# A change to a kernel

A Trainium2 kernel in raw Bass. Each change is traced through the code before it is run; then its result is given, and at the end why.

## The inputs

From the reference program:

~~~python
D_MODEL = 2048
BATCH = 1
SEQ = 256
DEPTH = 1
MIX_WIDTH = D_MODEL
HEAD_DIM = 128
DELTA_WIDTH = MIX_WIDTH // 2
N_DELTA_HEADS = DELTA_WIDTH // HEAD_DIM
DILATED_WIDTH = MIX_WIDTH - DELTA_WIDTH
N_DILATED_HEADS = DILATED_WIDTH // HEAD_DIM
DILATION_PAIRS = ((128, 1), (512, 4), (2048, 16))
N_BRANCH = 3
ATTN_BLOCK = 128
DELTA_CHUNK = 64
SHORT_CONV_WIDTH = 5
FFN_CONV_WIDTH = 3
D_FF = 5632
ROPE_THETA = 500000.0
ROT_DIM = HEAD_DIM // 4
NORM_EPS = 1e-6
NEG_INF = -1e30
PROJ_WIDTH = 4 * DELTA_WIDTH + 4 * N_DELTA_HEADS + 3 * N_BRANCH * DILATED_WIDTH
CTX_LEN = 256
GRID_W = 64
W_BRANCH = D_MODEL // 2
NA_HEADS = 16
NA_HEAD_DIM = W_BRANCH // NA_HEADS
NA_WIN_H = 8
NA_WIN_W = 16
POOL_WINDOWS = (2, 4, 8, 16)
POOL_GROUPS = len(POOL_WINDOWS)
POOL_GROUP_DIM = W_BRANCH // POOL_GROUPS
RWKV_HEAD_DIM = 64
RWKV_HEADS = W_BRANCH // RWKV_HEAD_DIM
RWKV_LORA = 64
RMS_EPS = 1e-6
LNX_EPS = 64e-5
NEG_INF_2 = -1e30
D_IN = int(sum(IN_SIZES))
def setup_inputs(seed=0):
    out = dict(first_inputs(seed))
    for name, value in second_inputs(seed + 1).items():
        if name != "x":
            out[name + "_2"] = value
    return out
def setup_inputs(seed=0):
    import zlib
    import numpy as np
    out = dict(_drawn_inputs(seed))
    spreads = {}
    factors = {'norm_mix_w': 3.861,
     'delta_norm_w': 6.03,
     'norm_ffn_w': 3.936,
     'norm_final_w': 2.72,
     'norm_g_2': 3.874,
     'b_mod_2': 3.989,
     'na_rpb_2': 200.0,
     'pool_scale_2': 17.894,
     'rw_w2_2': 8.0,
     'rw_k_k_2': 38.0,
     'rw_k_a_2': 4.713,
     'rw_lnx_g_2': 64.0,
     'rw_lnx_b_2': 200.0}
    for name, (base, spread) in spreads.items():
        noise = np.random.default_rng([zlib.crc32(name.encode()), seed]).standard_normal(out[name].shape)
        drawn = base * np.exp(spread * noise) if base else spread * noise
        out[name] = jnp.asarray(drawn.astype(out[name].dtype))
    for name, factor in factors.items():
        out[name] = (out[name] * factor).astype(out[name].dtype)
    return out
~~~

## The kernel

This version passes the check below. Parts that the changes do not touch are left out, as marked.

~~~python
import concourse.bass as bass
from concourse import mybir
import numpy as np
F32 = mybir.dt.float32
FR = mybir.dt.float32r
I32 = mybir.dt.int32
ACT = mybir.ActivationFunctionType
ALU = mybir.AluOpType
AX = mybir.AxisListType
P = 128
D = 2048
KT = D // P
T = 256
TT = T // P
HEADS = 8
DFF = 5632
FT = DFF // P
CHUNK = 64
EPS = 1e-6
# ... lines 20 to 22 left out
GRID, WIN = 64, 16
DECAY = -float(np.exp(-0.5))
LNX_EPS = 64e-5
WT = 8
class Chain:
    def __init__(self, eng, sem):
        self.eng, self.sem, self.n, self.it, self.per = eng, sem, 0, None, 0
    def enter(self, it, per):
        self.it, self.per, self.base = it, per, self.n
# ... lines 32 to 34 left out
        self.it = None
# ... lines 36 to 48 left out
def at(p, add=0, div=1, mul=1):
    k, it, per = p
# ... lines 51 to 86 left out
    at_, out = 0, {}
# ... lines 88 to 100 left out
        lo, hi = np.maximum(t - win // 2, 0), np.minimum(t + win // 2, T)
# ... lines 102 to 113 left out
def program(nc, a, out):
    base = -(-nc.sbuf_base // 64) * 64
    sems, mem = {}, {}
    def S(name):
        if name not in sems:
            sems[name] = nc.alloc_semaphore(name)
        return sems[name]
    def place(name, kb, shape, dtype=F32):
        mem[name] = nc.alloc_sbuf_tensor_at(name, shape, dtype, offset=base + int(kb * 1024))
        return mem[name]
# ... lines 124 to 129 left out
    consts = place("consts", 80, [P, ncc])
    small = place("small", 87.3125, [P, 1100])
    C = lambda name, j=0, n=P: consts[:, cc[name][0] + j * n:cc[name][0] + (j + 1) * n]
# ... lines 133 to 136 left out
    g_mix, g_ffn, g_fin = smalls(0, 16), smalls(16, 16), smalls(32, 16)
# ... lines 138 to 141 left out
    CUR = 470
# ... lines 143 to 154 left out
    mixed = place("mixed", W0 + 16, [P, KT, T])
# ... lines 156 to 158 left out
    qkv = place("qkv", D0 + 12.25, [P, 12, T])
    Oacc = place("Oacc", D0 + 12.25 + 8, [P, 4, T])
# ... lines 161 to 171 left out
    sq = place("sq", I0, [P, KT, T])
    dinv = (NT, N_, A_, AT, B2, B2T, A4, XT, M_)
    PS = nc.alloc_psum_tensor("banks", [P, 8, 512], F32)
    banks = [PS[:, i, :] for i in range(8)]
    b4 = lambda i: banks[i][:, :].rearrange("p (m c) -> p m c", m=4)
# ... lines 177 to 183 stand in the diff
        n += per * trips
    total = n
    def act_split(act, p, w=KT * P):
# ... lines 187 to 190 left out
    def dve_split(dve, p, w=KT * P):
        s = p[0] % 2
        dve.wait_ge(S("panel_hi"), at(p, 1, 1, 4))
        nc.vector.tensor_tensor(w_lo[:, s, 0:w], ring[:, s, 0:w], w_hi[:, s, 0:w].bitcast(F32),
                                ALU.subtract).then_inc(S("panel_split"), 1)
    def ahead(p, k=2):
# ... lines 197 to 209 stand in the diff
        last.then_inc(S("panel_used"), 1)
    def project2(pe, p, rhs, bank):
# ... lines 212 to 215 left out
        for k in range(KT):
            hi, lo = w_hi[:, s, k * P:(k + 1) * P], w_lo[:, s, k * P:(k + 1) * P]
# ... lines 218 to 223 left out
    pbank = lambda p, n=T: banks[6 + p[0] % 2][:, 0:n]
    bars = {}
    def barrier(eng):
        bars[id(eng)] = bars.get(id(eng), 0) + 1
        eng.drain().then_inc(S("phase_done"), 1)
# ... lines 229 to 251 stand in the diff
    def inv8(sg, k):
# ... lines 253 to 363 left out
    def inv_pool(pool, sg, buf):
# ... lines 365 to 368 left out
        for l in range(3):
            for h in range(2):
                if l:
# ... lines 372 to 379 stand in the diff
    def split_act(act, k, gain):
        nc.scalar.activation(x_hi[:, k, :], x[:, k, :], ACT.Copy, scale=gain[:, k:k + 1]).then_inc(S("xh_ready"), 1)
    def split_dve(dve, n, k, gain):
        dve.wait_ge(S("xh_ready"), n)
        nc.vector.scalar_tensor_tensor(x_lo[:, k, :], x[:, k, :], gain[:, k:k + 1], x_hi[:, k, :].bitcast(F32),
                                       ALU.mult, ALU.subtract).then_inc(S("xl_ready"), 1)
# ... lines 386 to 398 stand in the diff
                split_act(act, k, g_mix)
            if j == 1:
                act_split(act, (0, None, 0))
            if j == 3:
                act_split(act, (1, None, 0))
        for j in range(4):
            nc.scalar.activation(sq[:, 4 * j:4 * j + 4, :], x[:, 4 * j:4 * j + 4, :], ACT.Square).then_inc(S("sq_ready"), 1)
        root_act(act, 1, RS[0][:, :])
# ... lines 407 to 417 stand in the diff
        pe.wait_ge(S("panel_split"), at(p, 3))
        pe.wait_ge(S("proj_read"), at(p, 1))
        for k in range(KT):
            if k % 4 == 0:
                pe.wait_ge(S("xl_ready"), k + 4)
            hi, lo = w_hi[:, 0, k * P:(k + 1) * P], w_lo[:, 0, k * P:(k + 1) * P]
# ... lines 424 to 431 left out
            last = nc.tensor.matmul(banks[0][:, 0:T], C("ones"), sq[:, k, :], start=k == 0, stop=k == KT - 1)
# ... lines 433 to 468 left out
    def delta_pe(pe, it, fill):
        F = filler(fill)
        for k in range(16):
            p = (first[f"delta{it}"] + k, None, 0)
# ... lines 473 to 482 stand in the diff
                g = gcur[:, t, d, :]
                for k, m in enumerate((C("upto", d), C("before", 1 - d), C("chunk", 0), C("chunk", 1))):
# ... lines 485 to 497 left out
        for tau in range(2):
# ... lines 499 to 539 left out
            for d in range(2):
# ... lines 541 to 550 left out
# ... lines 551 to 560 stand in the diff
        return Sv[:, (0, 1, 2, 0)[2 * tau + c]]
    def delta_act(act, it, fill):
        F = filler(fill)
        for k in range(16):
            p = (first[f"delta{it}"] + k, None, 0)
            tick(act, act_split, p)
            if k < 12:
                act.wait_ge(S("convolved"), at((k + 1, it, 12)))
                nc.scalar.activation(qkv[:, k, :], qkv[:, k, :], ACT.Silu).then_inc(S("silued"), 1)
            else:
                act.wait_ge(S("proj_read"), at(p, 3))
# ... lines 572 to 584 stand in the diff
# ... lines 585 to 588 left out
        for tau in range(2):
# ... lines 590 to 596 left out
            for d in range(2):
                ti = delta_tile(d, tau)
                act.wait_ge(S("xt_ready"), at((tau * 2 + d + 1, it, 4)))
                for j in range(4):
                    last = nc.scalar.activation(Kt[:, d, j, :], ktok[:, ti, j, :], ACT.Copy,
                                                scale=esum[:, 1, ti, d, j:j + 1])
                last.then_inc(S("kt_ready"), 1)
            for c in range(2):
                F(1)
                for d in range(2):
# ... lines 607 to 612 left out
                    for j in range(4):
                        last = nc.scalar.activation(Vn[rows, d, j, :], b4(2 + d)[rows, j, :], ACT.Copy,
                                                    scale=bcur[rows, ti, d, j:j + 1])
                    last.then_inc(S("vnew_ready"), 1)
# ... lines 617 to 626 stand in the diff
# ... lines 627 to 630 left out
        for k in range(16):
            p = (first[f"delta{it}"] + k, None, 0)
            dve.wait_ge(S("panel_used"), at(p, 3))
            dst = raw[:, k, 2:2 + T] if k < 12 else zg[:, k - 12, :]
# ... lines 635 to 646 left out
        n1 = lambda k, per: at((k, it, per))
        i4 = lambda d: slice(it * 4 + d * 8, it * 4 + d * 8 + 4)
        for d in range(2):
            nc.vector.tensor_copy(gcur[:, :, d, :], gates_f[:, :, i4(d)])
            nc.vector.tensor_copy(bcur[:, :, d, :], beta[:, :, i4(d)])
# ... lines 652 to 664 stand in the diff
            z = slice(2 * j, 2 * j + 2)
            if j < 2:
                nc.vector.scalar_tensor_tensor(qkv[:, z, :], qkv[:, z, :], QSCALE, sq[:, r, :], ALU.mult, ALU.mult)
# ... lines 668 to 734 left out
# ... lines 735 to 747 stand in the diff
            F(1)
            last = nc.vector.tensor_tensor(sq[:, r, :], Oacc[:, 2 * j:2 * j + 2, :], sq[:, r, :], ALU.mult)
# ... lines 750 to 759 left out
                nc.gpsimd.tensor_tensor(NT[:, d], NT[:, d], bc(C("before", d)), ALU.mult).then_inc(S("nt_ready"), 1)
# ... lines 761 to 763 left out
    QK = [place(f"QK{u}", D0 + 6 + 6 * u, [P, 2 * NBR, T]) for u in range(2)]
    VC = [place(f"VC{u}", D0 + 18 + 3 * u, [P, NBR, T]) for u in range(2)]
# ... lines 766 to 808 left out
    EV = (place("EV0", 120, [P, 4, T]), place("EV2", D0 + 43, [P, 4, T]))
    cond_in = place("cond_in", 204.5, [P, 2 * KT])
    CC = place("CC", 204.75, [P, KT, 32])
    MOD = place("MOD", 207, [P, 3 * KT, 2])
# ... lines 813 to 815 left out
    LAST = HEADS - 1
# ... lines 817 to 926 left out
    mx_lo = place("mx_lo", D0 + 64.5, [P, KT, T], FR)
    sqw = place("sqw", D0, [P, 2, T])
# ... lines 929 to 935 stand in the diff
            s = p[0] % 2
            if k0 == 0:
                pe.wait_ge(S("panel_split"), at(p, 3))
                pe.wait_ge(S("proj_read"), at(p, 1))
            for k in range(k0, k1):
                hi, lo = w_hi[:, s, k * P:(k + 1) * P], w_lo[:, s, k * P:(k + 1) * P]
# ... lines 942 to 1041 left out
        wide = lambda ap: ap.rearrange("p (a t) -> p a t", a=1).to_broadcast([32, 2, T])
# ... lines 1043 to 1098 left out
    def add_pe(pe):
        for k in range(2, KT):
            p = (first["wout"] + k, None, 0)
            project(pe, p, lambda t: (mx_hi[:, t, :], mx_lo[:, t, :]), pbank(p))
# ... lines 1103 to 1119 stand in the diff
            p = (first["wout"] + k, None, 0)
            dve.wait_ge(S("panel_used"), at(p, 3))
            nc.vector.tensor_tensor(x[:, k, :], pbank(p), x[:, k, :], ALU.add).then_inc(S("proj_read"), 1)
# ... lines 1123 to 1133 left out
    def up_act(act):
# ... lines 1135 to 1137 left out
        for i in range(FT):
# ... lines 1139 to 1148 stand in the diff
        def product(i):
            dve.wait_ge(S("up_silu"), i + 1)
            dve.wait_ge(S("up_conv"), 2 * i + 2)
# ... lines 1152 to 1156 left out
        for i in range(FT):
            for g in range(2):
                p = (first["up"] + 2 * i + g, None, 0)
# ... lines 1160 to 1166 stand in the diff
                ch(nc.vector.scalar_tensor_tensor(fcv[:, b, g, :], fraw[:, b, g, 1:1 + T], w(1), fcv[:, b, g, :],
# ... lines 1168 to 1178 stand in the diff
            p = (first["down"] + k, None, 0)
# ... lines 1180 to 1185 stand in the diff
                pe.wait_ge(S("h_ready"), 1 + FT - 4)
            if c == 0 and kt >= FT - 4:
                pe.wait_ge(S("h_ready"), 1 + kt + 1)
            o = banks[6 + c % 2][:, 0:T]
            hi, lo = (w[:, s, (g % KT) * P:(g % KT + 1) * P] for w in (w_hi, w_lo))
# ... lines 1191 to 1195 left out
            if kt == FT - 1:
                if g % KT == KT - 1:
                    pe.wait_ge(S("panel_used"), at(p, 3))
# ... lines 1199 to 1208 stand in the diff
                dve.wait_ge(S("down_ready"), c + 1)
# ... lines 1210 to 1263 stand in the diff
    NVT = [place(f"NVT{u}", 174 + 2 * u, [P, 4, P]) for u in range(2)]
# ... lines 1265 to 1268 left out
    NCM = place("NCM", 202, [P, GRID])
    NSCALE = 64.0 ** -0.5
    def na_pe(pe, it):
# ... lines 1272 to 1301 left out
        for u in range(2):
            for k in range(4):
                p = (first["na"] + u * 4 + k, it, 8)
# ... lines 1305 to 1311 stand in the diff
                    if k == 1:
# ... lines 1313 to 1350 left out
    def na_dve(dve, ch, it):
# ... lines 1352 to 1376 left out
        for u in range(2):
# ... lines 1378 to 1383 stand in the diff
                        scaled(0)
# ... lines 1385 to 1468 left out
    spill_x = nc.dram_tensor("spill_x", [P, KT, T], F32, kind="Internal").ap()
# ... lines 1470 to 1502 left out
        for kt in range(WT):
# ... lines 1504 to 1521 left out
        for kt in range(WT):
# ... lines 1523 to 1556 left out
        for kt in range(WT):
# ... lines 1558 to 1571 left out
    def kv_pool(pool):
        for kt in range(WT):
# ... lines 1574 to 1581 left out
        pool.wait_ge(S("kv_stored"), 96 * WT)
    b_hi = place("b_hi", 164, [P, 3 * WT, T], FR)
    b_lo = place("b_lo", 140, [P, 3 * WT, T], FR)
# ... lines 1585 to 1591 stand in the diff
# ... lines 1592 to 1686 left out
        last = nc.vector.tensor_tensor(w_lo[:, s, c], ring[:, s, c], w_hi[:, s, c].bitcast(F32), ALU.subtract)
# ... lines 1688 to 1730 left out
# ... lines 1731 to 1740 stand in the diff
    SQy = place("SQy", 92, [P, 2, T])
    ELc = [s2(424 + 8 * k, 8).rearrange("p (m c) -> p m c", c=2) for k in range(2)]
    ct0 = cc["upto"][0]
    ctab = consts[:, ct0:ct0 + 8 * CHUNK]
# ... lines 1745 to 2026 left out
        def squares(it_):
            act.wait_ge(S("rw_dve"), vv("cent", it_))
            nc.scalar.activation(SQy[:, :, :], Y_[:, :, :], ACT.Square).then_inc(S("rw_act"), 1)
            aa.here("sq", it_)
# ... lines 2031 to 2335 left out
    def rw_pool(pool):
# ... lines 2337 to 2356 left out
        for g in range(NG):
# ... lines 2358 to 2364 left out
            if tau == 3:
                pool.wait_ge(S("rw_dve"), vv("bonus_in", it_))
                pool.dma_start(RA[:, :, :], vlat_d[2 * it_:2 * it_ + 2].rearrange("j p t -> p j t")).then_inc(S("vlat_loaded"), 16)
# ... lines 2368 to 2378 stand in the diff
            p = (first["tail"] + op, None, 0)
# ... lines 2380 to 2404 left out
    def tail_pool(pool):
# ... lines 2406 to 2408 left out
        for op in range(WT):
            if op == 2:
                pool.dma_start(x[:, :, :], spill_x).then_inc(S("spilled"), 16)
            if op >= 2:
                pool.wait_ge(S("merge_step"), op - 1)
# ... lines 2414 to 2440 stand in the diff
           "na": "w_na", "pool": "w_pool", "lora": "w_lora", "kv": "w_kv", "wout2": "w_out2"}
    @block.sync
    def _(sp):
        def load(p, panel, w=KT * P):
            s = p[0] % 2
            sp.wait_ge(S("panel_split"), at(p, 1))
# ... lines 2447 to 2452 stand in the diff
            if name == "gates":
# ... lines 2454 to 2483 left out
            elif trips == 1:
                for k in range(per):
                    load((first[name] + k, None, 0), a[src[name]][k, :, :])
            else:
# ... lines 2488 to 2497 stand in the diff
        dil_pe(pe, mix_pe(pe, 2))
        add_pe(pe)
        pe.wait_ge(S("xl_ready"), 2 * KT)
# ... lines 2501 to 2512 stand in the diff
        pe.wait_ge(S("tables_loaded"), 48)
        with pe.Fori(0, 4) as it:
# ... lines 2515 to 2518 left out
        barrier(pe)
        pe.wait_ge(S("whole_ready"), 4)
# ... lines 2521 to 2531 stand in the diff
# ... lines 2532 to 2534 left out
        for it in range(2):
# ... lines 2536 to 2539 left out
# ... lines 2540 to 2551 stand in the diff
        with act.Fori(0, 4) as it:
# ... lines 2553 to 2557 left out
# ... lines 2558 to 2567 stand in the diff
        dve.sem_inc(S("panel_split"), 2)
# ... lines 2569 to 2571 left out
        for it in range(2):
# ... lines 2573 to 2576 left out
# ... lines 2577 to 2597 stand in the diff
            ch.leave(4)
        barrier(dve)
# ... lines 2600 to 2608 left out
        barrier(dve)
# ... lines 2610 to 2621 stand in the diff
        for name in ("delta_done", "h_ready", "na_out", "pool_out", "nvt_ready", "npt_ready"):
            pool.sem_inc(S(name), 1)
        pool.dma_start(cond_in[:, :], a["cond"]).then_inc(S("side_loaded"), 16)
        pool.dma_start(pos_i[:, :], a["pos"]).then_inc(S("side_loaded"), 16)
# ... lines 2626 to 2644 stand in the diff
        with pool.Fori(0, 4) as it:
            pool_pool(pool, it)
        pool.wait_ge(S("spilled"), 16)
        barrier(pool)
        kv_pool(pool)
# ... lines 2650 to 2659 stand in the diff
# ... lines 2660 to 2687 left out
    small = [per_channel(i["norm_mix_w"][0]), per_channel(i["norm_ffn_w"][0]), per_channel(i["norm_final_w"]), cw,
             rows(np.concatenate([i["a_log_fwd"][0], i["a_log_bwd"][0]])),
             rows(np.concatenate([i["dt_bias_fwd"][0], i["dt_bias_bwd"][0]])),
             i["delta_norm_w"][0].reshape(P, 1), cf]
# ... lines 2692 to 2738 left out
~~~

## The check

Each version is built for the chip and then run in the instruction-level simulator with its race detector on. The run must end, and the outputs must be finite and agree with the reference within bounds. A version can fail by a data race, a semaphore race, a deadlock, NaN or inf, wrong values, a read of memory that it has not written, or a refusal by the build. The simulator fills memory that was never written with NaN and refuses most reads of bytes that still belong to an earlier tile.

## Change 1, to the kernel above

~~~diff
--- before.py
+++ after.py
@@ -177,7 +177,7 @@
     plan = [("gates", 1, 1), ("delta0", 16, 1), ("mix0", 18, 1), ("delta1", 16, 1), ("mix1", 18, 1), ("mix2", 36, 1),
             ("wout", 2, 8), ("up", 2 * FT, 1), ("down", FT, 1),
             ("na", 8, 4), ("pool", 4, 4), ("lora", 1, 1), ("kv", 2, 8), ("fill", 80, 1),
-            ("tail", 8, 1), ("wout2", 2, 8)]
+            ("tail", 8, 1), ("wout2", KT, 1)]
     first, n = {}, 0
     for name, per, trips in plan:
         first[name] = n
@@ -197,13 +197,15 @@
         return (p[0] + k, p[1], p[2])
     def tick(eng, split, p, w=KT * P):
         split(eng, ahead(p), w)
-    def project(pe, p, rhs, out_ap, tiles=KT):
+    def project(pe, p, rhs, out_ap, tiles=KT, ready=None):
         s = p[0] % 2
         pe.wait_ge(S("panel_split"), at(p, 3))
         pe.wait_ge(S("proj_read"), at(p, 1))
         for k in range(tiles):
             hi, lo = w_hi[:, s, k * P:(k + 1) * P], w_lo[:, s, k * P:(k + 1) * P]
             xh, xl = rhs(k)
+            if ready:
+                pe.wait_ge(S(ready), KT + k + 1)
             nc.tensor.matmul(out_ap, hi, xh, start=k == 0, stop=False)
             nc.tensor.matmul(out_ap, hi, xl, start=False, stop=False)
             last = nc.tensor.matmul(out_ap, lo, xh, start=False, stop=k == tiles - 1)
@@ -229,23 +231,6 @@
         eng.wait_ge(S("phase_done"), 4 * bars[id(eng)])
     for i in range(2):
         S(f"panel_loaded{i}")
-    def norm_pe(pe, c):
-        pe.wait_ge(S("sq_ready"), 18 + c)
-        for k in range(KT):
-            last = nc.tensor.matmul(banks[0][:, 0:T], C("ones"), sq[:, k, :], start=k == 0, stop=k == KT - 1)
-        last.then_inc(S("ss_ready"), 1)
-    def norm_act(act, c, src):
-        nc.scalar.activation(sq[:, :, :], src, ACT.Square).then_inc(S("sq_ready"), 1)
-        act.wait_ge(S("var_ready"), c)
-        nc.scalar.activation(rstd, rstd, ACT.Sqrt).then_inc(S("std_ready"), 1)
-    rstd = mixed[:, 0, :]
-    def norm_dve(dve, ch, c, src, dst):
-        dve.wait_ge(S("ss_ready"), c)
-        nc.vector.tensor_scalar(rstd, banks[0][:, 0:T], 1.0 / D, EPS, ALU.mult, ALU.add).then_inc(S("var_ready"), 1)
-        dve.wait_ge(S("std_ready"), c)
-        ch(nc.vector.reciprocal(rstd, rstd))
-        nc.vector.tensor_tensor(dst, src, rstd.rearrange("p (a t) -> p a t", a=1).to_broadcast([P, KT, T]),
-                                ALU.mult).then_inc(S("normed"), 1)
     STEPS = 20
     def step(sg, k):
         return at((sg[0] * STEPS + k, sg[1], sg[2] * STEPS))
@@ -372,8 +357,7 @@
                     pool.wait_ge(S("inv_pe"), step(sg, 5 + 4 * l + h))
                 nc.gpsimd.tensor_tensor(M_[:, h], N_[:, h], bc(C("merge", l)), ALU.mult).then_inc(S("inv_pool"), 1)
     def load_first(pool):
-        pool.dma_start(small[:, 0:CUR], a["small"]).then_inc(S("loaded0"), 16)
-        pool.dma_start(consts[:, :], a["consts"]).then_inc(S("loaded0"), 16)
+        pool.dma_start(consts[:, :], a["consts"]).then_inc(S("consts_loaded"), 16)
     def load_x(sp, j):
         sp.dma_start(x[:, 4 * j:4 * j + 4, :], a["x"][:, 4 * j:4 * j + 4, :]).then_inc(S(f"x_loaded{j}"), 16)
     RS = (place("RS0", 119, [P, T]), place("RS2", D0 + 47.5, [P, T]), place("RSU", 205.5, [P, T]))
@@ -386,13 +370,13 @@
     def root_act(act, c, r):
         act.wait_ge(S("var_ready"), c)
         nc.scalar.activation(r, r, ACT.Sqrt).then_inc(S("std_ready"), 1)
-    def root_dve(dve, ch, c, r):
+    def root_dve(dve, ch, c, r, b=0):
         dve.wait_ge(S("ss_ready"), c)
-        nc.vector.tensor_scalar(r, banks[0][:, 0:T], 1.0 / D, EPS, ALU.mult, ALU.add).then_inc(S("var_ready"), 1)
+        nc.vector.tensor_scalar(r, banks[b][:, 0:T], 1.0 / D, EPS, ALU.mult, ALU.add).then_inc(S("var_ready"), 1)
         dve.wait_ge(S("std_ready"), c)
         ch(nc.vector.reciprocal(r, r))
     def start_act(act):
-        act.wait_ge(S("loaded0"), 32)
+        act.wait_ge(S("small_loaded"), 16)
         for j in range(4):
             act.wait_ge(S(f"x_loaded{j}"), 16)
             for k in range(4 * j, 4 * j + 4):
@@ -407,11 +391,12 @@
     def start_dve(dve, ch):
         for k in range(KT):
             if k == 0:
-                dve.wait_ge(S("loaded0"), 32)
+                dve.wait_ge(S("small_loaded"), 16)
             split_dve(dve, k + 1, k, g_mix)
             if k == 7:
                 dve_split(dve, (0, None, 0))
         dve_split(dve, (1, None, 0))
+        nc.vector.tensor_copy(GF1, g_fin)
         root_dve(dve, ch, 1, RS[0][:, :])
     def gates_pe(pe):
         p = (first["gates"], None, 0)
@@ -473,10 +458,10 @@
             project(pe, p, rhs_x, pbank(p))
         n1 = lambda k, per: at((k, it, per))
         F(3)
-        pe.wait_ge(S("qk_sq"), n1(1, 1))
+        pe.wait_ge(S("head_sq"), n1(1, 2))
         for b in range(4):
             last = nc.tensor.matmul(banks[b][:, :], C("ones"), sq[:, 2 * b:2 * b + 2, :], start=True, stop=True)
-        last.then_inc(S("qk_ss"), 1)
+        last.then_inc(S("head_ss"), 1)
         pe.wait_ge(S("gcur_ready"), n1(1, 1))
         for t in range(TT):
             for d in range(2):
@@ -551,10 +536,10 @@
                 last.then_inc(S("o_ready"), 1)
             F(1)
         F(2)
-        pe.wait_ge(S("o_sq"), n1(1, 1))
+        pe.wait_ge(S("head_sq"), n1(2, 2))
         for b in range(2):
             last = nc.tensor.matmul(banks[b][:, :], C("ones"), sq[:, 2 * b:2 * b + 2, :], start=True, stop=True)
-        last.then_inc(S("o_ss"), 1)
+        last.then_inc(S("head_ss"), 1)
         for _ in fill:
             pass
     def state(tau, c):
@@ -572,13 +557,13 @@
                 nc.scalar.activation(zg[:, k - 12, :], zg[:, k - 12, :], ACT.Silu).then_inc(S("z_gate"), 1)
         n1 = lambda k, per: at((k, it, per))
         act.wait_ge(S("silued"), n1(12, 12))
-        nc.scalar.activation(sq[:, 0:8, :], qkv[:, 0:8, :], ACT.Square).then_inc(S("qk_sq"), 1)
+        nc.scalar.activation(sq[:, 0:8, :], qkv[:, 0:8, :], ACT.Square).then_inc(S("head_sq"), 1)
         act.wait_ge(S("sums_ready"), n1(1, 1))
         nc.scalar.activation(esum, banks[4][:, 0:64].rearrange("p (k t d j) -> p k t d j", k=4, t=TT, d=2),
                              ACT.Exp).then_inc(S("esum_ready"), 1)
         F(5)
-        act.wait_ge(S("qk_var"), n1(1, 1))
-        nc.scalar.activation(sq[:, 8:16, :], sq[:, 8:16, :], ACT.Sqrt).then_inc(S("qk_std"), 1)
+        act.wait_ge(S("head_var"), n1(1, 2))
+        nc.scalar.activation(sq[:, 8:16, :], sq[:, 8:16, :], ACT.Sqrt).then_inc(S("head_std"), 1)
         F(10)
         act.wait_ge(S("kv_turned"), n1(1, 1))
         for t in range(TT):
@@ -617,10 +602,10 @@
                 F(2)
             F(1)
         act.wait_ge(S("o_whole"), n1(1, 1))
-        nc.scalar.activation(sq[:, 0:4, :], Oacc[:, :, :], ACT.Square).then_inc(S("o_sq"), 1)
+        nc.scalar.activation(sq[:, 0:4, :], Oacc[:, :, :], ACT.Square).then_inc(S("head_sq"), 1)
         F(2)
-        act.wait_ge(S("o_var"), n1(1, 1))
-        nc.scalar.activation(sq[:, 4:8, :], sq[:, 4:8, :], ACT.Sqrt).then_inc(S("o_std"), 1)
+        act.wait_ge(S("head_var"), n1(2, 2))
+        nc.scalar.activation(sq[:, 4:8, :], sq[:, 4:8, :], ACT.Sqrt).then_inc(S("head_std"), 1)
         for _ in fill:
             pass
     def delta_dve(dve, ch, it, fill):
@@ -652,13 +637,13 @@
             last = nc.vector.tensor_scalar(nbcur[:, :, d, :], beta[:, :, i4(d)], -1.0, None, ALU.mult)
         last.then_inc(S("gcur_ready"), 1)
         F(3)
-        dve.wait_ge(S("qk_ss"), n1(1, 1))
+        dve.wait_ge(S("head_ss"), n1(1, 2))
         for b in range(4):
             last = nc.vector.tensor_scalar(sq[:, 8 + 2 * b:10 + 2 * b, :], banks[b][:, :].rearrange("p (a t) -> p a t", a=2),
                                            EPS, None, ALU.add)
-        last.then_inc(S("qk_var"), 1)
+        last.then_inc(S("head_var"), 1)
         F(2)
-        dve.wait_ge(S("qk_std"), n1(1, 1))
+        dve.wait_ge(S("head_std"), n1(1, 2))
         for j in range(4):
             r = slice(8 + 2 * j, 10 + 2 * j)
             ch(nc.vector.reciprocal(sq[:, r, :], sq[:, r, :]))
@@ -735,13 +720,13 @@
         dve.wait_ge(S("o_read"), n1(4, 4))
         dve.sem_inc(S("o_whole"), 1)
         F(2)
-        dve.wait_ge(S("o_ss"), n1(1, 1))
+        dve.wait_ge(S("head_ss"), n1(2, 2))
         for b in range(2):
             last = nc.vector.tensor_scalar(sq[:, 4 + 2 * b:6 + 2 * b, :], banks[b][:, :].rearrange("p (a t) -> p a t", a=2),
                                            1.0 / P, EPS, ALU.mult, ALU.add)
-        last.then_inc(S("o_var"), 1)
+        last.then_inc(S("head_var"), 1)
         F(2)
-        dve.wait_ge(S("o_std"), n1(1, 1))
+        dve.wait_ge(S("head_std"), n1(2, 2))
         for j in range(2):
             r = slice(4 + 2 * j, 6 + 2 * j)
             ch(nc.vector.reciprocal(sq[:, r, :], sq[:, r, :]))
@@ -929,7 +914,7 @@
     def wout_sum(pe, k):
         pe.wait_ge(S("sq_ready"), 4 + k + 1)
         nc.tensor.matmul(banks[0][:, 0:T], C("ones"), sqw[:, k % 2, :], start=k == 0,
-                         stop=k == KT - 1).then_inc(S("wout_sum"), 1)
+                         stop=k == KT - 1).then_inc(S("tile_sum"), 1)
     def wout_tiles(pe, k0, k1):
         for j in range(2):
             p = (first["wout"] + j, None, 0)
@@ -1103,17 +1088,17 @@
             wout_sum(pe, k - 2)
         for k in range(KT - 2, KT):
             wout_sum(pe, k)
-        pe.wait_ge(S("wout_sum"), KT)
+        pe.wait_ge(S("tile_sum"), KT)
         pe.sem_inc(S("ss_ready"), 1)
     def add_act(act):
         for k in range(KT):
             p = (first["wout"] + k, None, 0)
             act.wait_ge(S("proj_read"), at(p, 3))
             split_act(act, k, g_ffn)
+            tick(act, act_split, p)
             if k >= 2:
-                act.wait_ge(S("wout_sum"), k - 1)
+                act.wait_ge(S("tile_sum"), k - 1)
             nc.scalar.activation(sqw[:, k % 2, :], x[:, k, :], ACT.Square).then_inc(S("sq_ready"), 1)
-            tick(act, act_split, p)
         root_act(act, 2, RS[2][:, :])
     def add_dve(dve, ch):
         for k in range(KT):
@@ -1139,10 +1124,10 @@
             for g in range(2):
                 p = (first["up"] + 2 * i + g, None, 0)
                 tick(act, act_split, p)
-                if g == 0 and i:
+                if g == 1 and i:
                     high(i - 1)
-                act.wait_ge(S("up_conv"), 2 * i + g + 1)
                 if g == 0:
+                    act.wait_ge(S("up_conv"), 2 * i + 1)
                     nc.scalar.activation(fcv[:, i % 2, 0, :], fcv[:, i % 2, 0, :], ACT.Silu).then_inc(S("up_silu"), 1)
         high(FT - 1)
     def up_dve(dve, ch):
@@ -1160,7 +1145,6 @@
                 b = i % 2
                 dve.wait_ge(S("panel_used"), at(p, 3))
                 nc.vector.tensor_tensor(fraw[:, i % 2, g, 1:1 + T], pbank(p), RS[2][:, :], ALU.mult).then_inc(S("proj_read"), 1)
-                tick(dve, dve_split, p)
                 dve.wait_ge(S("proj_read"), at(p, 3))
                 w = lambda c: cw_ffn[:, i * 6 + g * 3 + c:i * 6 + g * 3 + c + 1]
                 ch(nc.vector.tensor_scalar(fcv[:, b, g, :], fraw[:, b, g, 0:T], w(0), None, ALU.mult))
@@ -1168,11 +1152,47 @@
                                                   ALU.mult, ALU.add))
                 nc.vector.scalar_tensor_tensor(fcv[:, b, g, :], fraw[:, b, g, 2:2 + T], w(2), fcv[:, b, g, :],
                                                ALU.mult, ALU.add).then_inc(S("up_conv"), 1)
+                tick(dve, dve_split, p)
                 if i:
                     (product, low)[g](i - 1)
         product(FT - 1)
         low(FT - 1)
+    small2 = place("small2", 87.3125, [P, 480])
+    s2 = lambda at_, n: small2[:, at_:at_ + n]
+    G2, BM, GF2, PSC = s2(0, 16), s2(16, 48), s2(64, 16), s2(80, 8)
+    MU, W0P, A0P = s2(88, 24), s2(112, 16), s2(128, 16)
+    KKP, KAP, RKP, LGP, LBP = (s2(144 + 8 * k, 8) for k in range(5))
+    GSC = s2(312, 32).rearrange("p (c k) -> p c k", c=2)
+    MUI, MUH = s2(344, 24), s2(368, 24)
+    KAI = s2(392, 8)
+    NST = s2(400, 24)
+    XK = place("XK", 48, [P, 2, 15360], FR)
+    xk_hi = lambda c, k: XK[:, 1 - c, (KT + k) * T:(KT + k + 1) * T]
+    xk_lo = lambda c, k: XK[:, 1 - c, k * T:(k + 1) * T]
+    rhs_lc = lambda k: (XK[:, ::-1, (KT + k) * T:(KT + k + 1) * T], XK[:, ::-1, k * T:(k + 1) * T])
+    rhs_l = lambda k: (xk_hi(0, k), xk_lo(0, k))
+    xc = place("xc", 48, [P, KT, T])
+    B24 = place("B24", 140, [P, 3 * WT, T])
+    sqd = place("sqd", 196, [P, 2, T])
+    sqc = place("sqc", 198, [P, 4, T])
+    yb = place("yb", 198, [P, 4, T])
+    RC = place("RC", 203, [P, T])
+    R1 = place("R1", 204.5, [P, T])
+    RR = place("RR", 205.5, [P, T])
+    GF1, GG = small[:, 800:816], small[:, 816:832]
+    scratch = small[:, 832:833]
     NPD = FT
+    CTX_SQ, CTX_ROOT, CTX_TILE = 3, 9, 10
+    def down_sum(pe, c):
+        pe.wait_ge(S("sq_down"), c + 1)
+        for b in range(2):
+            last = nc.tensor.matmul(banks[b][:, 0:T], C("ones"), sqd[:, b, :], start=c == 0, stop=c == KT - 1)
+        last.then_inc(S("down_sum"), 1)
+    def ctx_sum(pe, j):
+        pe.wait_ge(S("sq_ctx"), j + 1)
+        for k in range(4):
+            last = nc.tensor.matmul(banks[2][:, 0:T], C("ones"), sqc[:, k, :], start=j + k == 0, stop=j + k == 6)
+        last.then_inc(S("ctx_sum"), 1)
     def down_pe(pe):
         for g in range(KT * FT):
             c, kt, k = g // FT, g % FT, g // KT
@@ -1180,6 +1200,11 @@
             s = p[0] % 2
             if g % KT == 0:
                 pe.wait_ge(S("panel_split"), at(p, 3))
+                if 0 <= k - CTX_SQ - 2 < 4:
+                    ctx_sum(pe, k - CTX_SQ - 2)
+                    if k == CTX_SQ + 5:
+                        pe.wait_ge(S("ctx_sum"), 4)
+                        pe.sem_inc(S("ss_ready"), 1)
             if kt == 0 and c >= 2:
                 pe.wait_ge(S("down_read"), c - 1)
             if c == 0 and kt == 0:
@@ -1199,10 +1224,70 @@
                     pe.sem_inc(S("down_ready"), 1)
                 else:
                     last.then_inc(S("down_ready"), 1)
+            if c and kt == 40:
+                down_sum(pe, c - 1)
+        down_sum(pe, KT - 1)
+    def ctx_act(act, k):
+        if k == CTX_SQ:
+            act.wait_ge(S("block2_loaded"), 48)
+        if CTX_SQ <= k < CTX_SQ + 4:
+            j = k - CTX_SQ
+            if j:
+                act.wait_ge(S("ctx_sum"), j)
+            nc.scalar.activation(sqc[:, :, :], xc[:, 4 * j:4 * j + 4, :], ACT.Square).then_inc(S("sq_ctx"), 1)
+        if k == CTX_ROOT:
+            root_act(act, 3, RC[:, :])
+        if CTX_TILE <= k < CTX_TILE + KT:
+            t = k - CTX_TILE
+            act.wait_ge(S("tok_scaled"), t + 1)
+            nc.scalar.activation(xc[:, t, :], xc[:, t, :], ACT.Identity, scale=GSC[:, 1, t:t + 1],
+                                 bias=MOD[:, t, 1:2]).then_inc(S("tok_moved"), 1)
+            act.wait_ge(S("tok_moved"), t + 1)
+            nc.scalar.copy(xk_hi(1, t), xc[:, t, :]).then_inc(S("tok_high"), 1)
     def down_act(act):
+        def squares(c):
+            act.wait_ge(S("down_read"), c + 1)
+            if c:
+                act.wait_ge(S("down_sum"), c)
+            nc.scalar.activation(sqd[:, 0, :], x[:, c, :], ACT.Square)
+            nc.scalar.activation(sqd[:, 1, :], x[:, c, :], ACT.Square, scale=GF1[:, c:c + 1]).then_inc(S("sq_down"), 1)
+        c = 0
         for k in range(NPD):
             tick(act, act_split, (first["down"] + k, None, 0))
-    def down_dve(dve):
+            while c < KT and (c + 1) * FT <= k * KT:
+                squares(c)
+                c += 1
+            ctx_act(act, k)
+        squares(KT - 1)
+        nc.scalar.activation(scratch, C("ones")[:, 0:1], ACT.Sqrt)
+        act.wait_ge(S("var_ready"), 4)
+        nc.scalar.activation(RR[:, :], RR[:, :], ACT.Sqrt, scale=1.0 / D).then_inc(S("std_ready"), 1)
+        nc.scalar.activation(R1[:, :], R1[:, :], ACT.Sqrt).then_inc(S("std_ready"), 1)
+        for k in range(KT + 1):
+            if k < KT:
+                act.wait_ge(S("tok_scaled"), KT + k + 1)
+                nc.scalar.activation(yb[:, k % 4, :], yb[:, k % 4, :], ACT.Identity, scale=GG[:, k:k + 1],
+                                     bias=MOD[:, k, 0:1]).then_inc(S("tok_moved"), 1)
+            if k:
+                act.wait_ge(S("tok_moved"), KT + k)
+                nc.scalar.copy(xk_hi(0, k - 1), yb[:, (k - 1) % 4, :]).then_inc(S("tok_high"), 1)
+    def ctx_dve(dve, ch, k):
+        if k == 1:
+            dve.wait_ge(S("block2_loaded"), 48)
+            ch(nc.vector.tensor_tensor(MOD[:, :, :], MOD[:, :, :], BM.rearrange("p (k a) -> p k a", a=1).to_broadcast([P, 3 * KT, 2]), ALU.add))
+            for c in range(2):
+                ch(nc.vector.scalar_tensor_tensor(GSC[:, c], MOD[:, KT:2 * KT, c], 1.0, G2, ALU.add, ALU.mult))
+            ch(nc.vector.tensor_tensor(GG, GSC[:, 0], GF1, ALU.mult))
+        if k == CTX_ROOT:
+            root_dve(dve, ch, 3, RC[:, :], 2)
+        if CTX_TILE <= k < CTX_TILE + KT:
+            t = k - CTX_TILE
+            nc.vector.tensor_tensor(xc[:, t, :], xc[:, t, :], RC[:, :], ALU.mult).then_inc(S("tok_scaled"), 1)
+        if CTX_TILE < k <= CTX_TILE + KT:
+            t = k - CTX_TILE - 1
+            dve.wait_ge(S("tok_high"), t + 1)
+            nc.vector.tensor_tensor(xk_lo(1, t), xc[:, t, :], xk_hi(1, t).bitcast(F32), ALU.subtract).then_inc(S("xk_ready"), 1)
+    def down_dve(dve, ch):
         c = 0
         for k in range(NPD):
             while c < KT and (c + 1) * FT <= k * KT:
@@ -1210,54 +1295,25 @@
                 nc.vector.tensor_tensor(x[:, c, :], banks[6 + c % 2][:, 0:T], x[:, c, :], ALU.add).then_inc(S("down_read"), 1)
                 c += 1
             tick(dve, dve_split, (first["down"] + k, None, 0))
+            ctx_dve(dve, ch, k)
         dve.wait_ge(S("down_ready"), KT)
         nc.vector.tensor_tensor(x[:, KT - 1, :], banks[6 + (KT - 1) % 2][:, 0:T], x[:, KT - 1, :], ALU.add).then_inc(S("down_read"), 1)
-    small2 = place("small2", 87.3125, [P, 480])
-    s2 = lambda at_, n: small2[:, at_:at_ + n]
-    G2, BM, GF2, PSC = s2(0, 16), s2(16, 48), s2(64, 16), s2(80, 8)
-    MU, W0P, A0P = s2(88, 24), s2(112, 16), s2(128, 16)
-    KKP, KAP, RKP, LGP, LBP = (s2(144 + 8 * k, 8) for k in range(5))
-    GSC = s2(312, 32).rearrange("p (c k) -> p c k", c=2)
-    MUI, MUH = s2(344, 24), s2(368, 24)
-    KAI = s2(392, 8)
-    NST = s2(400, 24)
-    xk_hi = place("xk_hi", 48, [P, 2, KT, T], FR)
-    xk_lo = place("xk_lo", 108, [P, 2, KT, T], FR)
-    xc = place("xc", 140, [P, KT, T])
-    B24 = place("B24", 140, [P, 3 * WT, T])
-    sq2 = place("sq2", 168, [P, KT, T])
-    rstd2 = place("rstd2", 184, [P, T])
-    def norm2_pe(pe, c, src_sem_count):
-        pe.wait_ge(S("sq_ready"), 18 + src_sem_count)
-        for k in range(KT):
-            last = nc.tensor.matmul(banks[0][:, 0:T], C("ones"), sq2[:, k, :], start=k == 0, stop=k == KT - 1)
-        last.then_inc(S("ss_ready"), 1)
-    def norm2_act(act, n, src, c, hi):
-        if c:
-            act.wait_ge(S("mod_split"), 1)
-        nc.scalar.activation(sq2[:, :, :], src, ACT.Square).then_inc(S("sq_ready"), 1)
-        act.wait_ge(S("var_ready"), n)
-        nc.scalar.activation(rstd2[:, :], rstd2[:, :], ACT.Sqrt).then_inc(S("std_ready"), 1)
-        if hi is not None:
-            act.wait_ge(S("modulated"), c + 1)
-            nc.scalar.copy(hi, sq2[:, :, :]).then_inc(S("mod_hi"), 1)
-    def norm2_dve(dve, ch, n, src, c, hi, lo):
-        dve.wait_ge(S("ss_ready"), n)
-        nc.vector.tensor_scalar(rstd2[:, :], banks[0][:, 0:T], 1.0 / D, EPS, ALU.mult, ALU.add).then_inc(S("var_ready"), 1)
-        dve.wait_ge(S("std_ready"), n)
-        ch(nc.vector.reciprocal(rstd2[:, :], rstd2[:, :]))
-        ch(nc.vector.tensor_tensor(sq2[:, :, :], src, rstd2[:, :].rearrange("p (a t) -> p a t", a=1).to_broadcast([P, KT, T]),
-                                   ALU.mult))
-        if hi is None:
-            return
-        for k in range(KT):
-            last = nc.vector.tensor_scalar(sq2[:, k, :], sq2[:, k, :], GSC[:, c, k:k + 1], MOD[:, k, c:c + 1],
-                                           ALU.mult, ALU.add)
-        last.then_inc(S("modulated"), 1)
-        dve.wait_ge(S("mod_hi"), c + 1)
-        nc.vector.tensor_tensor(lo, sq2[:, :, :], hi.bitcast(F32), ALU.subtract).then_inc(S("mod_split"), 1)
-    rhs_lc = lambda k: (xk_hi[:, :, k, :], xk_lo[:, :, k, :])
-    rhs_l = lambda k: (xk_hi[:, 0, k, :], xk_lo[:, 0, k, :])
+        dve.wait_ge(S("down_sum"), KT)
+        ch(nc.vector.tensor_scalar(R1[:, :], banks[0][:, 0:T], 1.0 / D, EPS, ALU.mult, ALU.add))
+        nc.vector.scalar_tensor_tensor(RR[:, :], R1[:, :], EPS * D, banks[1][:, 0:T], ALU.mult, ALU.add).then_inc(S("var_ready"), 1)
+        dve.wait_ge(S("std_ready"), 4)
+        ch(nc.vector.reciprocal(RR[:, :], RR[:, :]))
+        for k in range(KT + 1):
+            if k < KT:
+                if k >= 4:
+                    dve.wait_ge(S("xk_ready"), KT + k - 3)
+                nc.vector.tensor_tensor(yb[:, k % 4, :], x[:, k, :], RR[:, :], ALU.mult).then_inc(S("tok_scaled"), 1)
+            if k:
+                dve.wait_ge(S("tok_high"), KT + k)
+                nc.vector.tensor_tensor(xk_lo(0, k - 1), yb[:, (k - 1) % 4, :], xk_hi(0, k - 1).bitcast(F32),
+                                        ALU.subtract).then_inc(S("xk_ready"), 1)
+        dve.wait_ge(S("std_ready"), 5)
+        ch(nc.vector.reciprocal(R1[:, :], R1[:, :]))
     NAQ = [place(f"NAQ{u}", 164 + 5 * u, [P, T]) for u in range(2)]
     NAK = [place(f"NAK{u}", 165 + 5 * u, [P, 2 * T]) for u in range(2)]
     NAV = [place(f"NAV{u}", 167 + 5 * u, [P, 2 * T]) for u in range(2)]
@@ -1305,7 +1361,7 @@
                 if k in (1, 2):
                     project2(pe, p, rhs_lc, banks[6 + p[0] % 2])
                 else:
-                    project(pe, p, rhs_l, pbank(p))
+                    project(pe, p, rhs_l, pbank(p), ready="xk_ready" if u == k == 0 else None)
                 if u == 1:
                     if k == 0:
                         scores(0)
@@ -1378,6 +1434,10 @@
             for k in range(4):
                 p = (first["na"] + u * 4 + k, it, 8)
                 tick(dve, dve_split, p)
+                if u == 0:
+                    one_x = x[:, bass.ds(it * 4 + k, 1), :]
+                    nc.vector.scalar_tensor_tensor(one_x, one_x, GF1[:, bass.ds(it * 4 + k, 1)],
+                                                   R1[:, :].rearrange("p (a t) -> p a t", a=1), ALU.mult, ALU.mult)
                 if u == 1:
                     if k == 0:
                         masked(0)
@@ -1585,7 +1645,7 @@
     GL = place("GL", 188, [P, 2, 2, T])
     MG = place("MG", 192, [P, 2, T])
     wbank = lambda p: banks[6 + p[0] % 2][:, :].rearrange("p (o t) -> p o t", o=2)
-    RA = place("RA", 136, [P, 2, T])
+    RA = place("RA", 60, [P, 2, T])
     RG = place("RG", 194, [P, 2, T])
     FILL = []
     for it_ in range(4):
@@ -1731,10 +1791,10 @@
     q4 = lambda name, kb: place(name, kb, [P, 4, P])
     LdE = q4("LdE", 102)
     LcE = (q4("Lc0", 104), q4("Lc1", 106))
-    TmA = (q4("Tm0", 124), q4("Tm1", 126))
-    AaK, BT_ = q4("AaK", 128), q4("BT_", 130)
-    KIN = place("KIN", 132, [P, 2, 4, P])
-    KDs = place("KDs", 138, [P, 2, T])
+    TmA = (q4("Tm0", 48), q4("Tm1", 50))
+    AaK, BT_ = q4("AaK", 52), q4("BT_", 54)
+    KIN = place("KIN", 56, [P, 2, 4, P])
+    KDs = place("KDs", 62, [P, 2, T])
     Y_ = place("Y_", 196, [P, 2, T])
     WA = place("WA", 198, [P, 2, 2, P])
     St = [place(f"St{k}", 200 + k, [P, 4, CHUNK]) for k in range(3)]
@@ -2368,11 +2428,11 @@
             if g + 1 < NG:
                 pool.wait_ge(S("rw_mm"), mm("y", g) if tau >= 2 else mm("ds", g, 1))
                 values_in(g + 1)
-    m_hi = place("m_hi", 48, [P, KT, T], FR)
-    m_lo = place("m_lo", 64, [P, KT, T], FR)
-    TG = place("TG", 124, [P, 2, 2, T])
-    TP = place("TP", 128, [P, 2, 2, T])
-    TM = place("TM", 132, [P, 2, 2, T])
+    m_hi = place("m_hi", 108, [P, KT, T], FR)
+    m_lo = place("m_lo", 124, [P, KT, T], FR)
+    TG = place("TG", 48, [P, 2, 2, T])
+    TP = place("TP", 52, [P, 2, 2, T])
+    TM = place("TM", 56, [P, 2, 2, T])
     def tail_pe(pe):
         pe.wait_ge(S("rw_dve"), vv("blo", 3))
         for op in range(WT):
@@ -2414,27 +2474,52 @@
             pool.dma_start(TG[:, op % 2], gate_d[op]).then_inc(S(f"tail_loaded{op % 2}"), 16)
             pool.dma_start(TP[:, op % 2], part_d[op]).then_inc(S(f"tail_loaded{op % 2}"), 16)
         pool.wait_ge(S("spilled"), 32)
-    def last_pe(pe, it, k0=0):
-        for k in range(2):
-            p = (first["wout2"] + k0 + k, it, 2)
+    xg = place("xg", 140, [P, KT, T])
+    sqf = place("sqf", 156, [P, 2, T])
+    RF = place("RF", 158, [P, T])
+    def last_sum(pe, k):
+        pe.wait_ge(S("sq_ready"), 20 + k + 1)
+        nc.tensor.matmul(banks[0][:, 0:T], C("ones"), sqf[:, k % 2, :], start=k == 0,
+                         stop=k == KT - 1).then_inc(S("tile_sum"), 1)
+    def last_pe(pe):
+        for k in range(KT):
+            p = (first["wout2"] + k, None, 0)
             project(pe, p, lambda t: (m_hi[:, t, :], m_lo[:, t, :]), pbank(p))
-    def last_act(act, it):
-        for k in range(2):
-            p = (first["wout2"] + k, it, 2)
+            if k >= 2:
+                last_sum(pe, k - 2)
+        for k in range(KT - 2, KT):
+            last_sum(pe, k)
+        pe.wait_ge(S("tile_sum"), 2 * KT)
+        pe.sem_inc(S("ss_ready"), 1)
+    def last_act(act):
+        for k in range(KT):
+            p = (first["wout2"] + k, None, 0)
             act.wait_ge(S("proj_read"), at(p, 3))
-            tick(act, act_split, p)
-    def last_dve(dve, it, k0=0, more=True):
-        for k in range(2):
-            p = (first["wout2"] + k0 + k, it, 2)
+            if k >= 2:
+                act.wait_ge(S("tile_sum"), KT + k - 1)
+            nc.scalar.activation(sqf[:, k % 2, :], x[:, k, :], ACT.Square).then_inc(S("sq_ready"), 1)
+            if k < KT - 2:
+                tick(act, act_split, p)
+            nc.scalar.activation(xg[:, k, :], x[:, k, :], ACT.Copy, scale=GF2[:, k:k + 1]).then_inc(S("gained"), 1)
+        nc.scalar.activation(s2(476, 1), C("ones")[:, 0:1], ACT.Sqrt)
+        root_act(act, 5, RF[:, :])
+    def last_dve(dve, ch):
+        for k in range(KT):
+            p = (first["wout2"] + k, None, 0)
             dve.wait_ge(S("panel_used"), at(p, 3))
-            if it is None:
-                xt, gate = x[:, k0 + k:k0 + k + 1, :], MOD[:, 2 * KT + k0 + k, 0:1]
-            else:
-                xt, gate = x[:, bass.ds(it * 2 + k, 1), :], MOD[:, bass.ds(it * 2 + (2 * KT + k), 1), 0:1].rearrange("p a c -> p (a c)")
-            nc.vector.scalar_tensor_tensor(xt, pbank(p).rearrange("p (a t) -> p a t", a=1), gate, xt,
+            nc.vector.scalar_tensor_tensor(x[:, k, :], pbank(p), MOD[:, 2 * KT + k, 0:1], x[:, k, :],
                                            ALU.mult, ALU.add).then_inc(S("proj_read"), 1)
-            if more:
+            if k < KT - 2:
                 tick(dve, dve_split, p)
+        dve.wait_ge(S("ss_ready"), 4)
+        nc.vector.tensor_scalar(RF[:, :], banks[0][:, 0:T], 1.0 / D, EPS, ALU.mult, ALU.add).then_inc(S("var_ready"), 1)
+        dve.wait_ge(S("std_ready"), 6)
+        ch(nc.vector.reciprocal(RF[:, :], RF[:, :]))
+        dve.wait_ge(S("gained"), KT)
+        for j in range(4):
+            z = xg[:, 4 * j:4 * j + 4, :]
+            nc.vector.tensor_tensor(z, z, RF[:, :].rearrange("p (a t) -> p a t", a=1).to_broadcast([P, 4, T]),
+                                    ALU.mult).then_inc(S("result"), 1)
     block_cm = nc.Block()
     block = block_cm.__enter__()
     src = {"delta0": "w_delta", "delta1": "w_delta", "wout": "w_out", "up": "w_up", "down": "w_down",
@@ -2447,6 +2532,7 @@
             sp.dma_start(ring[:, s, 0:w], panel).then_inc(S(f"panel_loaded{s}"), 16)
         def one_of(w, i):
             return w[bass.ds(i, 1), :, :].rearrange("a p c -> (a p) c")
+        sp.dma_start(small[:, 0:CUR], a["small"]).then_inc(S("small_loaded"), 16)
         load_x(sp, 0)
         load_x(sp, 1)
         for name, per, trips in plan:
@@ -2488,10 +2574,14 @@
                 with sp.Fori(0, trips) as it:
                     for k in range(per):
                         load((first[name] + k, it, per), one_of(a[src[name]], it * per + k))
+        for j in range(4):
+            sp.wait_ge(S("result"), j + 1)
+            sp.dma_start(out[:, 4 * j:4 * j + 4, :], xg[:, 4 * j:4 * j + 4, :]).then_inc(S("stored"), 16)
+        sp.wait_ge(S("stored"), 64)
     @block.tensor
     def _(pe):
         pe.sem_inc(S("panel_used"), 2)
-        pe.wait_ge(S("loaded0"), 32)
+        pe.wait_ge(S("consts_loaded"), 16)
         gates_pe(pe)
         for it in range(2):
             delta_pe(pe, it, mix_pe(pe, it))
@@ -2501,12 +2591,6 @@
         up_pe(pe)
         pe.wait_ge(S("proj_read"), first["down"] + 2)
         down_pe(pe)
-        barrier(pe)
-        norm_pe(pe, 3)
-        barrier(pe)
-        norm2_pe(pe, 0, 4)
-        norm2_pe(pe, 1, 5)
-        barrier(pe)
         with pe.Fori(0, 4) as it:
             na_pe(pe, it)
         barrier(pe)
@@ -2521,11 +2605,7 @@
         rw_pe(pe, fill_pe(pe))
         tail_pe(pe)
         pe.wait_ge(S("merge_lo"), WT)
-        with pe.Fori(0, 7) as it:
-            last_pe(pe, it)
-        last_pe(pe, None, 14)
-        barrier(pe)
-        norm2_pe(pe, 0, 6)
+        last_pe(pe)
     @block.scalar
     def _(act):
         act.sem_inc(S("proj_read"), 2)
@@ -2540,12 +2620,6 @@
         act.wait_ge(S("proj_read"), first["down"] + 2)
         act.sem_inc(S("proj_read"), NPD)
         down_act(act)
-        barrier(act)
-        norm_act(act, 3, x[:, :, :])
-        barrier(act)
-        norm2_act(act, 4, x[:, :, :], 0, xk_hi[:, 0])
-        norm2_act(act, 5, xc[:, :, :], 1, xk_hi[:, 1])
-        barrier(act)
         with act.Fori(0, 4) as it:
             na_act(act, it)
         barrier(act)
@@ -2558,10 +2632,7 @@
         barrier(act)
         rw_act(act, fill_act(act))
         tail_act(act)
-        with act.Fori(0, 7) as it:
-            last_act(act, it)
-        barrier(act)
-        norm2_act(act, 6, x[:, :, :], 0, None)
+        last_act(act)
     @block.vector
     def _(dve):
         ch = Chain(dve, S("dve_chain"))
@@ -2577,21 +2648,7 @@
         ch(nc.vector.memset(fraw[:, :, :, 0:1], 0.0))
         ch(nc.vector.memset(fraw[:, :, :, T + 1:T + 2], 0.0))
         up_dve(dve, ch)
-        down_dve(dve)
-        barrier(dve)
-        norm_dve(dve, ch, 3, x[:, :, :], x[:, :, :])
-        dve.wait_ge(S("normed"), 1)
-        wide = lambda g: g.rearrange("p (k a) -> p k a", a=1).to_broadcast([P, KT, T])
-        ch(nc.vector.tensor_tensor(x[:, :, :], x[:, :, :], wide(g_fin), ALU.mult))
-        barrier(dve)
-        dve.wait_ge(S("block2_loaded"), 48)
-        ch(nc.vector.tensor_tensor(MOD[:, :, :], MOD[:, :, :], BM.rearrange("p (k a) -> p k a", a=1).to_broadcast([P, 3 * KT, 2]), ALU.add))
-        for c in range(2):
-            ch(nc.vector.scalar_tensor_tensor(GSC[:, c], MOD[:, KT:2 * KT, c], 1.0, G2, ALU.add, ALU.mult))
-        norm2_dve(dve, ch, 4, x[:, :, :], 0, xk_hi[:, 0], xk_lo[:, 0])
-        dve.wait_ge(S("block2_loaded"), 48)
-        norm2_dve(dve, ch, 5, xc[:, :, :], 1, xk_hi[:, 1], xk_lo[:, 1])
-        barrier(dve)
+        down_dve(dve, ch)
         with dve.Fori(0, 4) as it:
             ch.enter(it, CHAIN["na"])
             na_dve(dve, ch, it)
@@ -2610,12 +2667,7 @@
         rw_dve(dve, ch, fill_dve(dve))
         tail_dve(dve)
         dve.wait_ge(S("spilled"), 32)
-        with dve.Fori(0, 7) as it:
-            last_dve(dve, it)
-        last_dve(dve, None, 14, False)
-        barrier(dve)
-        norm2_dve(dve, ch, 6, x[:, :, :], 0, None, None)
-        nc.vector.tensor_tensor(sq2[:, :, :], sq2[:, :, :], wide(GF2), ALU.mult).then_inc(S("result"), 1)
+        last_dve(dve, ch)
     @block.gpsimd
     def _(pool):
         load_first(pool)
@@ -2626,19 +2678,19 @@
         for it in range(2):
             delta_pool(pool, it)
         dil_pool(pool)
-        barrier(pool)
-        barrier(pool)
+        pool.wait_ge(S("xl_ready"), 2 * KT)
         pool.dma_start(small2[:, 0:184], a["small2"]).then_inc(S("block2_loaded"), 16)
+        pool.dma_start(ctab, a["ctab"]).then_inc(S("block2_loaded"), 16)
+        pool.wait_ge(S("h_ready"), 1 + FT)
+        pool.dma_start(NCM[:, :], a["near"]).then_inc(S("tables_loaded"), 16)
+        pool.wait_ge(S("panel_used"), first["down"] + 2)
         pool.dma_start(xc[:, :, :], a["ctx"]).then_inc(S("block2_loaded"), 16)
-        pool.dma_start(ctab, a["ctab"]).then_inc(S("block2_loaded"), 16)
-        pool.wait_ge(S("block2_loaded"), 48)
-        barrier(pool)
-        pool.dma_start(spill_x, x[:, :, :]).then_inc(S("spilled"), 16)
-        pool.dma_start(NCM[:, :], a["near"]).then_inc(S("tables_loaded"), 16)
         pool.wait_ge(S("tables_loaded"), 16)
+        pool.wait_ge(S("xk_ready"), 2 * KT)
         with pool.Fori(0, 4) as it:
             na_pool(pool, it)
         barrier(pool)
+        pool.dma_start(spill_x, x[:, :, :]).then_inc(S("spilled"), 16)
         pool.dma_start(PM[:, :, :, :], a["pool_m"]).then_inc(S("tables_loaded"), 16)
         pool.dma_start(PWA[:, :, :, :], a["pool_w"]).then_inc(S("tables_loaded"), 16)
         pool.wait_ge(S("tables_loaded"), 48)
@@ -2650,10 +2702,6 @@
         barrier(pool)
         rw_pool(pool)
         tail_pool(pool)
-        barrier(pool)
-        pool.wait_ge(S("result"), 1)
-        pool.dma_start(out, sq2[:, :, :]).then_inc(S("stored"), 16)
-        pool.wait_ge(S("stored"), 16)
     block_cm.__exit__(None, None, None)
 CHAIN = {"na": 24}
 def panels(w):
~~~

### Trace

1. Hunks in order.
- `wout2` plan becomes 16×1; `project` gains `ready`; `norm_*` is removed.
- `small` is loaded by sync (`small_loaded`), consts by gpsimd (`consts_loaded`); `root_dve` takes a bank; `GF1` copy at small 800:816.
- `qk_*`/`o_*` become `head_*`; `wout_sum` becomes `tile_sum`; ticks and `high` move in add and up.
- `XK` [P,2,15360] at 48 replaces `xk_hi`/`xk_lo`. `xc` moves to 48. New: `sqd` 196, `sqc`/`yb` 198, `RC` 203, `R1` 204.5, `RR` 205.5.
- The down sums and the context norm run inside down, banks 0, 1, 2; x is scaled inside na.
- `RA`, `TmA`, `AaK`, `BT_`, `KIN`, `KDs`, `TG`, `TP`, `TM` move to 48..64; `m_hi`/`m_lo` to 108/124.
- The last phase is unrolled with `sqf`, `xg`, `RF`; sync stores the output. Four barriers go on each engine. The gpsimd loads move earlier.

2. Barriers. Removed: PE three around the norms and one after `last_pe`; ACT the same; DVE the same; gpsimd two before the `small2` load, one before the spill, one before the output. Each list loses four, so `4 * bars` stays matched.

3. Shared counters. `ss_ready`: 1 gates, 2 wout, 3 context, 4 last. `var_ready`: 1, 2, 3, 4 (`RR`), 5 (`RF`). `std_ready`: 1, 2, 3, 4 (`RR`), 5 (`R1`), 6; `root_act(act, 5, RF)` makes the sixth and DVE waits 6. `sq_ready`: 4 + 16 = 20, and `last_sum` waits 21..36. `tile_sum`: 16, then 32. For k=2, ACT waits `KT + 1` = 17, which is `last_sum(0)`, the reader of `sqf[0]`. All agree.

4. `head_*`: two increments per iteration, waited as 2·it+1 and 2·it+2. Each second increment follows work that depends on the first wait, so no wait can be met by a wrong increment.

5. Startup. ACT and DVE wait `small_loaded` 16 before the gains; PE waits `consts_loaded` 16 before `C("ones")`. Gpsimd reads masks in `inv_pool` only behind `inv_pe`, a PE signal. A leftover wait on `loaded0` would hang, but none is printed.

6. Up. DVE trip i, g=0 ticks, then product(i-1); g=1 ticks, then low(i-1). ACT g=0 ticks, waits `up_conv` 2i+1, runs Silu; g=1 ticks, then high(i-1). At i=1: ACT's g=1 tick precedes high(0), which needs product(0) from DVE g=0, needing `up_silu` 1 already given. Then DVE's g=1 tick gets `panel_hi`, and low(0) gets high(0). The last pair runs after the loops. The dropped g=1 wait is covered by `dve.wait_ge(S("up_conv"), 2 * i + 2)` in product. No cycle.

7. Loading `small2` 0:184 early. Is any of small still needed? `xl_ready` 32 means both gain splits are done, and `g_fin` was copied. The `small` list puts the FFN taps last: 48 gains, 120 conv taps, 32 gate rows, 1, so the taps start near 201, above 184. `GSC` 312:344 overlaps them, but DVE writes it at down k=1, after its own up reads. Whether 800:833 is free in small depends on omitted lines.

8. `xc` at 48. The load waits `h_ready` 45 and `panel_used` first["down"]+2, so every up projection has completed. The presumed occupants of 48..80, x_hi and x_lo, are then dead; their placement is omitted.

9. Down, deadlock question. ACT trip k first splits panel k+2, needing panel k used. squares(c-1) runs at k' = ceil(44c/16); PE's down_sum(c-1) is at g = 44c+40. For c=1: k'=3, panel 3 ends at g=63, sum at 84. For c=15: k'=42, panel ends at 687, sum at 700. In general 16k'+15 ≤ 44c+30 < 44c+40. squares(c) needs down_sum c, issued at 44c+40, before k·16 ≥ 44(c+1). No cycle.

10. Context sums. ACT k=3 gives `sq_ctx` 1; PE panel 5 sums it. ACT k=4 ticks panel 6, then waits `ctx_sum` 1; panel 5 was split at k=3, so PE arrives. The last sum is at panel 8, then `ss_ready` 3; DVE and ACT meet at k=9. Flags: start only at (0,0), stop only at (3,3). At k=10 DVE scales tile 0, ACT moves and rounds it; DVE waits `tok_high` 1 at k=11. The last low is at k=26, below 44.

11. PSUM. Down accumulates in 6/7, sums in 0/1, context in 2. DVE reads bank 2 only after `ss_ready` 3, and 0/1 after `down_sum` 16. The skill's PSUM page forbids two engines in one bank × quadrant at once; each handover is by semaphore. One hazard: `proj_read` was raised by NPD in advance, so it does not protect banks 6/7 at na's start. The first na project waits `xk_ready` ≥ 17 before its first matmul, and DVE gives that after its last read of bank 7. Closed.

12. Algebra. y = x·g/√R1 with R1 = S1/D+eps. The second norm factor times 1/√R1 is 1/√(S2/D + eps·R1). `RR` = R1·EPS·D + S2, square root with scale 1/D: equal. `GG` carries GSC·g. x is multiplied by GF1 and 1/√R1 at indices it·4+k, 0..15, once each, and spilled after the barrier. The previous spill wait stood after the pool phase, so na did not overwrite x before.

13. `XK`. c=0 lies in slot 1: lo 108..124, hi 124..140. c=1 in slot 0: lo 48..64, hi 64..80. Consts at 80..91.6 are not touched. `xk_lo(1,t)` replaces `xc[t]` exactly, elementwise on the same bytes. Step −15360 fits the 16-bit field; partitions come from dim 0 as the skill's SBUF page requires. Is the reversed slice accepted? The Trainium skill does not say, apart from mentioning negative steps as encodable. h over 108..140 is dead once `down_ready` reaches 16, before any c=0 write.

14. `yb` slots: at k=4 DVE waits `xk_ready` 17, tile 0's low done, and that followed ACT's copy. na buffers other than `NCM` (202, above `yb`) are written only after the first project, whose last wait is 32; gpsimd waits 32 also.

15. Moved rw buffers. All shift by −76 KiB, from the old c=1 lo area to the new one, so they alias the same dead data while fill reads c=0 at 108..140. `m_hi`/`m_lo` take c=0's place after fill; PE tail work precedes them. `TG`/`TP`/`TM` keep their overlap with `TmA`/`AaK`/`KIN`.

16. Last phase. Project k needs split k, made by the tick at k-2, before ACT's `tile_sum` wait at k. Ticks stop at 13, splitting panel 15. `xg` 140..156 and `sqf` overlay `b_lo`, whose PE reads precede wout2's first product. Sync stores after each `result`, and waits 64.

17. Weighing. No printed line gives a fault. Residual risks are the small columns 800:833, the occupants of 196..204 during down, and the reversed slice. The riskiest new access is na's first write to bank 6/7 without a barrier, closed by `pe.wait_ge(S(ready), KT + k + 1)`. The forecast is a pass.

Verdict before the run: it passes the check (chance of passing: 77 in 100).

### Result

The version passed the check. It also gave the right result on a Trainium2 chip.

## Why change 1 passed

A near version deadlocked:

~~~text
DeadlockException: Deadlock detected!
simulate(): machine quiescent with 38 timeline(s) still parked — deadlock:
  core 0 I-14642: parked on SemWait { wait: SyncWait { sync_type: semaphore, id: 172, ant_name: Some("sq_down"), wait_mode: sem_ge_imm, wait_value: Some(2), wait_reg: None }, receive_overhead_ns: 29 }
  core 0 I-32824: parked on SemWait { wait: SyncWait { sync_type: semaphore, id: 124, ant_name: Some("panel_used"), wait_mode: sem_ge_imm, wait_value: Some(218), wait_reg: None }, receive_overhead_ns: 4 }
[cut]
~~~

From that version to this one:

~~~diff
--- before.py
+++ after.py
@@ -1225,5 +1225,5 @@
                 else:
                     last.then_inc(S("down_ready"), 1)
-            if c and kt == 20:
+            if c and kt == 40:
                 down_sum(pe, c - 1)
         down_sum(pe, KT - 1)
~~~

The easiest place to break was where PE takes the down sums. `down_sum(pe, c - 1)` waits for `sq_down` c. ACT gives that in `squares(c - 1)` only on the first trip k with 16k ≥ 44c, after that trip's `tick`. The tick prepares panel k + 2 (`def ahead(p, k=2)`), so panel k must be used first, and its last product is g = 16k + 15. PE must therefore pass that product before it waits.

With `kt == 20`, c = 1 squeaks by: k = 3, panel end 63, sum at 64. For c = 2, k = 6: the panel ends at 111, but PE stops at 88 + 20 = 108. The message agrees. One instruction waits for `sq_down` 2. Another waits for `panel_used` 218; from the plan, first["down"] is 209, and 209 + 6 + 3 = 218, the completion of panel 6. Each side holds what the other needs.

`if c and kt == 40:` puts that sum at 128. Since 44c is a multiple of 4, 16k + 15 is at most 44c + 27, below 44c + 40 for every c. The rule comes from the code's queue order and semaphores, confirmed by the message. The chip run of this version also passed; the near version on a chip is not run.

The trace in hindsight. The forecast was right. Step 9 decided it: it set panel end against sum position, and its samples (63 against 84, 687 against 700) recount correctly. Its bound "≤ 44c+30" is loose but holds. Step 13 has one false extent: "Consts at 80..91.6". The `consts` tensor starts at 80 KiB, and 91.6 is the end of `small`, which starts at 87.3125; the conclusion stands, as XK's used part of slot 0 ends at 80. Step 7's tap start, step 8's occupants and step 13's `h` range rested on left-out lines. The result settles the doubts about the reversed slice, the columns 800:833 and the occupants of 196..204 for this version, on simulator and chip.

To carry over. When a reduction is slipped into a matmul stream whose weight panels are split by the same engine that makes the reduction's input, compare, for every output tile, the product where PE waits with the last product of the panel that engine must see used first.
